# A change to a kernel

A Trainium2 kernel in Tile. Each change is traced through the code before it is run; then its result is given, and at the end why.

## The inputs

From the reference program:

~~~python
D_MODEL = 1024
BATCH = 1
SEQ = 512
DEPTH = 2
DEC_BATCH = 8
DEC_SEQ = 8
PAST_LEN = 4096
PAGE_SIZE = 128
N_AB = (DEPTH + 1) // 2
N_CD = DEPTH // 2
D_MIX = D_MODEL
EPS = 1e-6
GDN_HEADS = 4
GDN_DK = D_MODEL // 8
GDN_DV = D_MODEL // 8
GDN_CONV = 4
GDN_CHUNK = 64
D_A = GDN_HEADS * GDN_DV
D_QKV = GDN_HEADS * (2 * GDN_DK + GDN_DV)
SGU_CHUNK = 128
SGU_GROUPS = 4
D_B = D_MIX - D_A
SGU_GW = D_B // SGU_GROUPS
D_IN_AB = D_QKV + D_A + 2 * GDN_HEADS + 2 * D_B
AB_SPLITS = [D_QKV, D_QKV + D_A, D_QKV + D_A + GDN_HEADS, D_QKV + D_A + 2 * GDN_HEADS,
             D_QKV + D_A + 2 * GDN_HEADS + D_B]
POOL_WINDOWS = (2, 4, 8, 16)
POOL_GROUPS = len(POOL_WINDOWS)
D_C = D_MIX // 2
POOL_GW = D_C // POOL_GROUPS
POOL_BUF = max(POOL_WINDOWS) - 1
D_D = D_MIX - D_C
S5_GW = 16
S5_GROUPS = D_D // S5_GW
S5_STATE = 64
D_IN_CD = D_C + D_D
D_FF = 4 * D_MODEL
D_PLE = 256
kernel_name = 'hybrid_gdn_sgu_pool_s5_step'
_first_inputs = setup_inputs
~~~

The reference program's inputs, by name, type and shape:

~~~text
x_prompt: float32 [1, 512, 1024]
x_sample: float32 [8, 8, 1024]
state_conv: float32 [1, 8, 3, 1536]
state_delta: float32 [1, 8, 4, 128, 128]
state_pool: float32 [1, 8, 15, 512]
state_s5_re: float32 [1, 8, 32, 64]
state_s5_im: float32 [1, 8, 32, 64]
p_prompt: float32 [2, 1, 512, 256]
p_sample: float32 [2, 8, 8, 256]
norm_mix: float32 [2, 1024]
norm_ffn: float32 [2, 1024]
norm_pe: float32 [2, 1024]
norm_final: float32 [1024]
w_in_ab: float32 [1, 1024, 3080]
conv_qkv: float32 [1, 4, 1536]
a_log: float32 [1, 4]
dt_bias: float32 [1, 4]
norm_o: float32 [1, 128]
ln_v_gain: float32 [1, 512]
ln_v_bias: float32 [1, 512]
w_spatial: float32 [1, 4, 128, 128]
b_spatial: float32 [1, 4, 128]
w_out_ab: float32 [1, 1024, 1024]
w_in_cd: float32 [1, 1024, 1024]
w_pool: float32 [1, 4, 128, 128]
pool_scale: float32 [1, 512]
lam_re: float32 [1, 32, 64]
lam_im: float32 [1, 32, 64]
log_dt: float32 [1, 32]
b_re: float32 [1, 32, 64, 16]
b_im: float32 [1, 32, 64, 16]
c_re: float32 [1, 32, 16, 64]
c_im: float32 [1, 32, 16, 64]
d_skip: float32 [1, 512]
w_glu: float32 [1, 512, 512]
b_glu: float32 [1, 512]
w_out_cd: float32 [1, 1024, 1024]
w_ffn_up: float32 [2, 1024, 4096]
w_ffn_down: float32 [2, 4096, 1024]
w_pe_proj: float32 [2, 256, 1024]
w_pe_gate: float32 [2, 1024, 1024]
~~~

## The kernel

This version passes the check below. Parts that the changes do not touch are left out, as marked.

~~~python
import numpy as np
from contextlib import ExitStack, contextmanager, nullcontext
import concourse.bass as bass
import concourse.tile as tile
from concourse import mybir
F32 = mybir.dt.float32
F32R = mybir.dt.float32r
I32 = mybir.dt.int32
AF = mybir.ActivationFunctionType
ALU = mybir.AluOpType
PSUM = bass.MemoryType.PSUM
DRAM = bass.MemoryType.DRAM
MUL, ADD, SUB, MAX, MIN = ALU.mult, ALU.add, ALU.subtract, ALU.max, ALU.min
T = 576
HT = 288
KU = 4
NTS = [128, 603]
EPS = 1e-6
def last(gen):
    while True:
        try:
            next(gen)
        except StopIteration as e:
            return e.value
def f(ap):
    return ap.bitcast(F32)
def chain(*gens):
    for x in gens:
        yield from x
class Net:
    def __init__(self, tc, ctx, I, O):
        self.tc, self.nc, self.ctx, self.I, self.O = tc, tc.nc, ctx, I, O
        P = lambda name, bufs, **k: ctx.enter_context(tc.tile_pool(name=name, bufs=bufs, **k))
        self.keep = P("keep", 1)
        self.hp = P("hp", 10)
        self.xp = P("xp", 8)
        self.wp = P("wp", 3)
# ... lines 38 to 40 left out
        self.lo = nc.vector
        self.queue, self.share, self.ready = [], 1, []
        self.vec = self.keep.tile([128, I["vec"].shape[1]], F32, name="vec")
        self.ident = self.keep.tile([128, 128], F32, name="ident")
        self.ones = self.keep.tile([128, 128], F32, name="ones")
        self.epst = self.keep.tile([128, 1], F32, name="epst")
# ... lines 47 to 49 left out
    def banks(self, big, sm):
        pool = lambda n, b: self.tc.tile_pool(name=n, bufs=b, space=PSUM, reuse_waits="tile")
        with pool("sm", sm) as self.sm, pool("big", big) as self.big:
            yield
    def prime(self, ins=None):
        with self.tc.issue_after(ins.ins) if ins is not None else nullcontext():
            t = self.rp.tile([128, 1], F32, name="pr", tag="pr", bufs=1)
            self.nc.scalar.activation(t, self.epst, AF.Abs_reciprocal_sqrt)
    def unit(self, src, kt):
        if self.ready:
            return self.ready.pop(0)
        return self.split_unit(self.load_unit(src, kt))
    def load_unit(self, src, kt):
        raw = self.wp.tile([128, kt, 128], F32, name="wraw", tag="wraw", padded_shape=[128, KU, 128], bufs=4)
        self.last = self.nc.sync.dma_start(raw, src)
        self.flush(self.share)
        return raw
    def split_unit(self, raw):
        nc, kt = self.nc, raw.shape[1]
        ps = [128, KU, 128]
        hi = self.wp.tile([128, kt, 128], F32R, name="whi", tag="whi", padded_shape=ps)
        lo = self.wp.tile([128, kt, 128], F32R, name="wlo", tag="wlo", padded_shape=ps)
        nc.scalar.copy(hi, raw)
        self.lo.tensor_sub(lo, raw, f(hi))
        return hi, lo
    def later(self, out, src, axis, n):
        step = out.shape[axis] // n
        for k in range(n):
            s = (slice(None),) * axis + (slice(k * step, k * step + step),)
            self.queue.append((out[s], src[s]))
    def flush(self, n=None):
        for o, i in self.queue[:n]:
            self.late(o, i)
        del self.queue[:n]
    def late(self, out, src):
        with self.tc.issue_after(self.last.ins):
            return self.nc.sync.dma_start(out, src)
    def mm3(self, ps, hi, lo, x, start, stop, cs=(0, 1)):
        mm = self.nc.tensor.matmul
        xh, xl = x
        for c in cs:
            o = ps[:, c, 0:HT]
            s = slice(c * HT, (c + 1) * HT)
            mm(o, hi, xh[:, s], start=start, stop=False)
            mm(o, hi, xl[:, s], start=False, stop=False)
            self.pe_last = mm(o, lo, xh[:, s], start=False, stop=stop)
    def linear(self, src, xs, name="lin"):
        return last(self.pieces(src, xs, name))
    def pieces(self, src, xs, name="lin"):
        ps = self.big.tile([128, 2, 512], F32, name=name, tag="big")
        k, n = 0, len(xs)
        assert n == src.shape[1]
        for a in range(0, n, KU):
            kt = min(KU, n - a)
            hi, lo = self.unit(src[:, a:a + kt], kt)
            for j in range(kt):
                self.mm3(ps, hi[:, j, :], lo[:, j, :], xs[k], k == 0, k == n - 1)
                k += 1
            if k < n:
                yield
        return ps[:, :, 0:HT]
    def split(self, x, pool=None, tag="x"):
        pool = pool or self.xp
        hi = pool.tile([128, T], F32R, name=tag + "h", tag=tag + "h")
        lo = pool.tile([128, T], F32R, name=tag + "l", tag=tag + "l")
        self.nc.scalar.copy(hi, x)
        self.nc.vector.tensor_sub(lo, x, f(hi))
        return hi, lo
    def norm_begin(self):
        self.acc = None
        self.xs = []
    def norm_tile(self, h, g, square=True):
        nc = self.nc
        hi = self.xp.tile([128, T], F32R, name="xh", tag="xh")
        lo = self.xp.tile([128, T], F32R, name="xl", tag="xl")
        nc.scalar.activation(hi, h, AF.Copy, scale=g)
        nc.vector.scalar_tensor_tensor(lo, h, g, f(hi), op0=MUL, op1=SUB)
        self.xs.append((hi, lo))
        if square:
            self.square(h)
    def square(self, h):
        nc = self.nc
        if self.acc is None:
            self.acc = self.rp.tile([128, T], F32, name="acc", tag="acc", bufs=1)
            nc.scalar.square(self.acc, h)
        else:
            sq = self.tp.tile([128, T], F32, name="sq", tag="sq", bufs=2)
            nc.scalar.square(sq, h)
            nc.gpsimd.tensor_add(self.acc, self.acc, sq)
    def norm_end(self, *more):
        self._r, self._acc = None, [self.acc, *more]
        return self.xs
    @property
    def r(self):
        if self._r is None:
            with self.tc.high_priority():
                self._r = self.factor()
        return self._r
    @property
    def r3(self):
        return c3(self.r)
    def factor(self, n=1024):
        y = self.tp.tile([128, T], F32, name="ny", tag="nt", padded_shape=NTS)
        t = self.tp.tile([128, T], F32, name="nt", tag="nt", padded_shape=NTS)
        r = self.rp.tile([128, T], F32, name="r", tag="r", bufs=1)
        for c in range(2):
            self.half_factor(c, y, t, r, n)
        return r
    def half_factor(self, c, y, t, r, n=1024):
        nc = self.nc
        al = (0.5 / n) ** (1 / 3)
        s = slice(c * HT, (c + 1) * HT)
        ps = self.sm.tile([128, 512], F32, name="ss", tag="sm")
        pv = ps[:, 0:HT]
        for a in self._acc:
            mm = nc.tensor.matmul(pv, self.ones, a[:, s], start=a is self._acc[0], stop=a is self._acc[-1])
        est = nc.scalar.activation(y[:, s], pv, AF.Abs_reciprocal_sqrt, bias=self.epst, scale=1.0 / (n * al * al))
        nc.vector.scalar_tensor_tensor(t[:, s], y[:, s], -1.0, y[:, s], op0=MUL, op1=MUL)
        nc.vector.scalar_tensor_tensor(t[:, s], pv, n * EPS, t[:, s], op0=ADD, op1=MUL)
        nc.vector.scalar_tensor_tensor(r[:, s], t[:, s], 3.0 * n * al * al, y[:, s], op0=ADD, op1=MUL)
        return mm, est
    def t2(self, name="t", tag=None, bufs=None):
        return self.tp.tile([128, T], F32, name=name, tag=tag or name, bufs=bufs)
def c3(t):
    return t.rearrange("p (c n) -> p c n", c=2)
def ffn(N, h, xs, up, down, after, psrc, step=lambda: None):
    nc, tc = N.nc, N.tc
    with tc.tile_pool(name="hid", bufs=16, reuse_waits="tile") as hp, \
            tc.tile_pool(name="ft", bufs=2, reuse_waits="tile") as ft:
        for half in range(2):
            hid = []
            for m in range(16):
                ps = N.linear(up[half * 16 + m], xs, "up")
                a = ft.tile([128, T], F32, name="fa", tag="fa")
                nc.vector.tensor_mul(c3(a), ps, N.r3)
                s = ft.tile([128, T], F32, name="fs", tag="fs")
                nc.vector.scalar_tensor_tensor(s, a, 0.0, a, op0=MAX, op1=MUL)
                hid.append(N.split(s, hp, "hid"))
                if half and m == 0:
                    p = load_p(N, psrc)
                step()
            if half:
                N.norm_begin()
            for m in range(8):
                ps = N.linear(down[m][:, half * 16:half * 16 + 16], hid, "down")
                nc.vector.tensor_add(c3(h[m]), c3(h[m]), ps)
                if half:
                    after(m)
                step()
    return p
def load_p(N, src):
    p = [N.hp.tile([128, T], F32, name="p0", tag="h"), N.tp.tile([128, T], F32, name="p1", tag="nt", padded_shape=NTS)]
    for k in range(2):
        N.late(p[k], src[:, k])
    return p
def pe(N, h, xs, gate, proj, p, after, perm=False, finish=None):
    nc, tc = N.nc, N.tc
    with tc.tile_pool(name="pet", bufs=2, reuse_waits="tile") as pt:
        p = [N.split(x, pt, "p") for x in p]
        def gated(m):
            ps = N.linear(gate[m], xs, "gate")
            g = pt.tile([128, T], F32, name="pg", tag="pg")
            nc.vector.tensor_mul(c3(g), ps, N.r3)
            a = nc.scalar.activation(g, g, AF.Sigmoid)
            if m == 7:
                N.prime(a)
            return g
        def product(m):
            pp = N.linear(proj[m], p, "proj")
            q = pt.tile([128, T], F32, name="pq", tag="pq")
            nc.scalar.copy(c3(q), pp)
            return q
        for m in range(6 if finish else 8):
            if m:
                q = product(m)
                g = gated(m)
            else:
                g = gated(m)
                q = product(m)
            nc.vector.tensor_mul(g, g, q)
            if perm:
                o = N.hp.tile([128, T], F32, name="h", tag="h")
                v = lambda a: a.rearrange("p (n j) -> p j n", j=8)
                nc.vector.tensor_add(o.rearrange("p (j n) -> p j n", j=8), v(h[m]), v(g))
                h[m] = o
            else:
                nc.vector.tensor_add(h[m], h[m], g)
            after(m)
        if not finish:
            return
        r, fin = N.r, N.tp.tile([128, T], F32, name="fin", tag="nt", padded_shape=NTS)
        gs = [gated(m) for m in (6, 7)]
        ws = [N.unit(proj[m], 2) for m in (6, 7)]
        pp = [N.big.tile([128, 2, 512], F32, name="proj", tag="big") for _ in ws]
        sq = [pt.tile([128, T], F32, name="pq", tag="pq") for _ in ws]
        y = N.tp.tile([128, T], F32, name="ny", tag="nt", padded_shape=NTS)
        t = N.tp.tile([128, T], F32, name="nt", tag="nt", padded_shape=NTS)
        out = pt.tile([128, 8, T], F32, name="out", tag="out", bufs=1)
        N.norm_end(*sq)
        for c in range(2):
            s = slice(c * HT, c * HT + HT)
            for i in range(2):
                for k in range(2):
                    N.mm3(pp[i], ws[i][0][:, k], ws[i][1][:, k], p[k], k == 0, k == 1, (c,))
            for i in range(2):
                nc.vector.tensor_mul(gs[i][:, s], gs[i][:, s], pp[i][:, c, 0:HT])
                nc.vector.tensor_add(h[6 + i][:, s], h[6 + i][:, s], gs[i][:, s])
                (nc.vector if i else nc.gpsimd).tensor_mul(sq[i][:, s], h[6 + i][:, s], h[6 + i][:, s])
            N.half_factor(c, y, t, fin)
            finish(out, s, fin)
# ... lines 260 to 281 left out
SAMPLE = 14
EARLY = 6
HELD = 2
UM = 1
RATE2 = (2, 2, 1, 1)
def rsqrt_small(N, pool, x, n, name, y=None):
    nc = N.nc
    sh = [128] + list(x.shape[1:])
    if y is None:
        y = pool.tile(sh, F32, name=name + "y", tag="rsy")[:x.shape[0]]
        t = pool.tile(sh, F32, name=name + "t", tag="rst")[:x.shape[0]]
    else:
        t = pool.tile(sh, F32, name=name + "t", tag="rst")[128 - x.shape[0]:]
# ... lines 295 to 300 left out
def bc(ap, n, axis):
    sh = list(ap.shape)
    v = ap.unsqueeze(axis)
    sh.insert(axis, n)
    return v.to_broadcast(sh)
def layer0(N, h, xs, I, O, V, after):
    nc, tc = N.nc, N.tc
    ident, ones = N.ident, N.ones
    def mm(*a, **k):
        N.pe_last = nc.tensor.matmul(*a, **k)
    tr = nc.tensor.transpose
    with ExitStack() as ctx:
        P = lambda name, bufs, **k: ctx.enter_context(tc.tile_pool(name=name, bufs=bufs, reuse_waits="tile", **k))
# ... lines 314 to 316 left out
        def bank(name):
            return N.sm.tile([128, 512], F32, name=name, tag="sm")
        cst = k1.tile([128, C0_N], F32, name="cst")
# ... lines 320 to 326 left out
        hist = k1.tile([128, 12, 8, 3], F32, name="hist")
        ab = k1.tile([128, 2, 4], F32, name="ab")
        cbuf = k1.tile([128, 12, 9, 3], F32, name="cbuf")
        wba_r = k1.tile([128, 8, 8], F32, name="wba_r")
# ... lines 331 to 333 left out
        vt = [wk.tile([128, 512], F32, name="vt", tag=n) for n in ("Lt", "Lt", "TT", "TT", "Pm")]
        wsp = wk.tile([128, 4, 128], F32, name="wsp", tag="Er")
        wsps = wk.tile([64, 4, 64], F32, name="wsps", tag="D1", padded_shape=[64, 4, 128])
        lnb = wk.tile([128, 2, 512], F32, name="lnb", tag="S0")
        bsp = wk.tile([128, 4, 192], F32, name="bsp", tag="S0", padded_shape=[128, 4, 256])
        first = [N.pieces(I["wA"][20 + m], xs, "zv") for m in range(2)]
        for g in first:
            next(g)
        for m in range(4):
            ps = last(first[m]) if m < 2 else N.linear(I["wA"][20 + m], xs, "zv")
            for o, i in (((cst, I["c0"]), (N.ident, I["ident"])), ((lnb, I["lnb"]),), ((wsp, I["wsp"]), (wsps, I["wsps"])), ((bsp, I["bsp"]),))[m]:
                N.late(o, i)
            t = N.hp.tile([128, T], F32, name="gv", tag="h")
            if m < 2:
                nc.scalar.copy(c3(t), ps)
                gv.append(t)
                continue
            for g in gv if m == 2 else ():
                nc.vector.tensor_mul(g, g, N.r)
                nc.scalar.activation(g, g, AF.Gelu_apprx_tanh)
            nc.vector.tensor_mul(c3(t), ps, N.r3)
            nc.scalar.activation(t, t, AF.Gelu_apprx_tanh)
            gv.append(t)
        nc.gpsimd.tensor_mul(wsp, wsp, bc(tri, 4, 1))
        nc.gpsimd.tensor_mul(wsps, wsps, bc(tris, 4, 1))
        mv = sml.tile([128, 5, 2], F32, name="mv", tag="mv")
        nc.vector.memset(mv[:, 4], 1.0)
        for c in range(5):
            n = 128 if c < 4 else 64
            pv = bank("pvt")
            for m in range(4):
                tr(pv[:n, m * 128:m * 128 + 128], gv[m][:, c * 128:c * 128 + n], ident)
            nc.scalar.copy(vt[c][:n], pv[:n])
            st = sml.tile([128, 6], F32, name="st", tag="st")
            nc.vector.bn_stats(st[:n], vt[c][:n])
            nc.vector.bn_aggr(mv[:n, c], st[:n])
        rv = sml.tile([128, 5], F32, name="rv", tag="rv")
# ... lines 371 to 373 left out
        for c in range(5):
            n = 128 if c < 4 else 64
            nc.vector.tensor_scalar(vt[c][:n], vt[c][:n], mv[:n, c, 0:1], rv[:n, c:c + 1], op0=SUB, op1=MUL)
            nc.gpsimd.tensor_mul(vt[c][:n], vt[c][:n], lnb[:n, 0])
            nc.gpsimd.tensor_add(vt[c][:n], vt[c][:n], lnb[:n, 1])
# ... lines 379 to 383 left out
        def u_tile(m):
            ps = yield from N.pieces(I["wA"][16 + m], xs, "zu")
            t = N.tp.tile([128, T], F32, name="zut", tag="nt", padded_shape=NTS)
            nc.vector.tensor_mul(c3(t), ps, N.r3)
            nc.scalar.activation(t, t, AF.Gelu_apprx_tanh)
            nc.gpsimd.tensor_mul(gu[m], gu[m], t)
            yield
        def mix(m):
            pm = bank("pm")
            for c in range(4):
                mm(pm[:, c * 128:c * 128 + 128], vt[c][:, m * 128:m * 128 + 128], wsp[:, m], start=True, stop=True)
            ps_ = bank("pms")
            mm(ps_[:, 0:64], vt[4][:64, m * 128:m * 128 + 128], wsps[:, m], start=True, stop=True)
            ob = k1.tile([128, T], F32, name=f"gu{m}")
            gu.append(ob)
            nc.vector.tensor_add(by4(ob[:, 0:512]), by4(pm), bc(bsp[:, m, 0:128], 4, 1))
            nc.vector.tensor_add(ob[:, 512:576], ps_[:, 0:64], bsp[:, m, 128:192])
        wba_h = k1.tile([128, 8, 8], F32R, name="wba_h")
        wba_l = k1.tile([128, 8, 8], F32R, name="wba_l")
        nc.scalar.copy(wba_h, wba_r)
        nc.vector.tensor_sub(wba_l, wba_r, f(wba_h))
        ps = N.big.tile([128, 2, 512], F32, name="zba", tag="big")
        for k in range(8):
            N.mm3(ps[:8], wba_h[:, k], wba_l[:, k], xs[k], k == 0, k == 7)
        z8 = N.tp.tile([8, T], F32, name="z8", tag="nt", padded_shape=[8, 603])
        nc.vector.tensor_mul(c3(z8), ps[:8, :, 0:HT], c3(N.r[:8]))
        zt = bank("zt")
        for c in range(5):
            w = 128 if c < 4 else 64
            tr(zt[:w, c * 8:c * 8 + 8], z8[:, c * 128:c * 128 + w], ident[:8, :8])
        zba = k1.tile([128, 5, 8], F32, name="zba_t")
# ... lines 415 to 418 left out
        beta = k1.tile(sh, F32, name="beta")
        g = k1.tile(sh, F32, name="g")
        m1 = k1.tile(sh, F32, name="m1")
        m2 = k1.tile(sh, F32, name="m2")
        ea = k1.tile([128, 4], F32, name="ea")
# ... lines 424 to 439 left out
        gc = k1.tile(sh, F32, name="gc")
        ngc = k1.tile(sh, F32, name="ngc")
        negc = k1.tile(sh, F32, name="negc")
        tails = k1.tile([64, 4], F32, name="tails")
# ... lines 444 to 448 left out
        dk = k1.tile([128, 4, 4], F32, name="dk")
        egl = k1.tile([128, 4, 4], F32, name="egl")
# ... lines 451 to 460 left out
        Ers = k1.tile([128, 4, 64], F32, name="Ers")
        D1s = k1.tile([64, 4, 64], F32, name="D1s")
# ... lines 463 to 467 left out
        Mk = k1.tile([128, 1088], F32, name="Mk")
        nc.gpsimd.memset(Mk, 0.0)
        def conv(m, out):
            ps = yield from N.pieces(I["wA"][m], xs, "qkv")
            E = N.tp.tile([128, 603], F32, name="E", tag="nt")
            Y = N.tp.tile([128, 600], F32, name="Y", tag="nt", padded_shape=NTS)
# ... lines 474 to 491 left out
        dstate = k1.tile([128, 4, 128], F32, name="dstate")
        blkc = lambda c: slice(c * 128, c * 128 + 128)
        t88 = lambda a: a.rearrange("p (b t) -> p b t", t=8)
        def project(e, i):
            m, n = ((4 + e, "k"), (e, "q"), (8 + e, "v"))[i]
            if e >= 2:
                o = N.hp.tile([128, T], F32, name=n + "f", tag="h")
            else:
                o = wk.tile([128, T], F32, name=n + "f", tag=n + "f")
            yield from conv(m, o)
            kqv[e].append(o)
            yield
        kqv = [[] for _ in range(4)]
        skq = k1.tile([128, 4, 2, 64], F32, name="skq")
        kts = k1.tile([64, 4, 128], F32, name="kts")
        vs = k1.tile([64, 4, 128], F32, name="vs")
        ws = k1.tile([128, 2, 4], F32, name="ws")
        def inv8(Ls, TTs, P, nb):
            n = len(Ls)
            ld = sml.tile([128, 8, 8], F32, name="ld", tag="ld")[:P]
            pl = bank("pl")
            d4 = [P, 4, 8, 8]
            for i, L in enumerate(Ls):
                l4 = ld[:, 4 * i:4 * i + 4]
                nc.vector.reduce_sum(l4, L.rearrange("p c (b i) -> p c i b", i=8), axis=mybir.AxisListType.X)
                X = L.rearrange("p c n -> p (c n)")[:, 0:256]
# ... lines 518 to 522 left out
            t8 = sml.tile([128, 8, 8], F32, name="t8", tag="t8")[:P, 0:4 * n]
            u8 = sml.tile([128, 8, 8], F32, name="u8", tag="u8")[:P, 0:4 * n]
# ... lines 525 to 534 left out
        def pair(e0, kqv):
            H = range(2)
            es = slice(e0, e0 + 2)
            big = lambda n, **k: [wk.tile([128, 4, 128], F32, name=n, tag=n, **k) for _ in H]
# ... lines 539 to 550 left out
            ss = sml.tile([128, 2, 2, 5], F32, name="ss", tag="ss")
            nc.gpsimd.memset(ss, 0.0)
            kt = big("kt")
            for i in H:
# ... lines 555 to 557 left out
                junk = wk.tile([128, 128], F32, name="junk", tag="junk")
# ... lines 559 to 581 left out
            w = sml.tile([128, 2, 5], F32, name="w", tag="w")
# ... lines 583 to 600 left out
            sa = sml.tile([128, 2, 5], F32, name="sa", tag="sa")
            cq = sml.tile([128, 2, 5], F32, name="cq", tag="cq")
            def scales():
                ra = rsqrt_small(N, sml, ss, 20, "ra")
                nc.vector.scalar_tensor_tensor(sa, ra[:, :, 0], -1.0, ss[:, :, 0], op0=MUL, op1=MUL)
                nc.vector.tensor_scalar(cq, ra[:, :, 1], -128.0 ** -0.5, None, op0=MUL)
# ... lines 607 to 660 left out
            so = sml.tile([128, 2, 4], F32, name="so", tag="so")
            S = [None, None]
            for c in range(4):
                for i in H:
                    pc = bank("pc")
                    rhs = va[i][:, c]
                    if c:
                        rhs = wk.tile([128, 128], F32, name="rhs", tag="rhs")
# ... lines 669 to 671 left out
                    u = wk.tile([128, 128], F32, name="u", tag="u")
# ... lines 673 to 675 left out
                    else:
                        Sn = wk.tile([128, 128], F32, name="S", tag="S", bufs=4)
# ... lines 678 to 687 left out
                    junk = wk.tile([128, 128], F32, name="junk", tag="junk")
# ... lines 689 to 700 left out
        def sample():
# ... lines 702 to 707 left out
            Ls = k1.tile([64, 4, 64], F32, name="Ls")
# ... lines 709 to 722 left out
            Tt = k1.tile([64, 4, 64], F32, name="Tt")
# ... lines 724 to 726 left out
            t_ = wk.tile([64, 4, 128], F32, name="ts", tag="ts", bufs=1)
# ... lines 728 to 738 left out
            junk = wk.tile([128, 128], F32, name="junk", tag="junk")
            sos = k1.tile([128, 4], F32, name="sos")
# ... lines 741 to 743 left out
            for e in range(4):
# ... lines 745 to 747 left out
                for a in range(2):
                    pss = bank("pss")
                    um = wk.tile([64, 4, 128], F32, name="um", tag="um")
# ... lines 751 to 760 left out
            ro = sml.tile([128, 4], F32, name="ros", tag="ros")
# ... lines 762 to 764 left out
        def load_S0(e):
            S0 = wk.tile([128, 8, 128], F32, name="S0", tag="S0")
            nc.sync.dma_start(S0, I["S0"][:, e])
            return S0
        ohs = k1.tile([128, 4, 128], F32, name="ohs")
        nc.gpsimd.memset(ohs, 0.0)
        outs = {}
        def load_h(m):
            h[m] = N.hp.tile([128, T], F32, name="h", tag="h")
            nc.scalar.dma_start(h[m], I["xT"][:, m])
        def out_a(m):
            load_h(m)
            ps = yield from part_a(m)
            nc.vector.tensor_add(c3(h[m]), c3(h[m]), ps)
            yield
        def part_a(m):
            return (yield from N.pieces(I["wout0"][m][:, 0:4], obs, "outa"))
        obs, held = [], []
        def ahead():
            obs.extend(N.split(t) for t in gu)
            for m in range(8 - EARLY, 8 - EARLY + HELD):
                held.append((yield from part_a(m)))
                yield
        def advance(gens, work, rate, until=None):
            n, live, gens = 0, [], list(gens)
            while until in live if until and n else gens or live:
                while gens and gens[0][0] <= n:
                    live.append(gens.pop(0)[1])
                for x in list(live):
                    if next(x, live) is live:
                        live.remove(x)
                with tc.issue_after(N.pe_last.ins):
                    for _ in range(rate[n] if n < len(rate) else 0):
                        next(work, None)
                n += 1
        def gate_tile(e):
            ps = yield from N.pieces(I["wA"][12 + e], xs, "zg")
            s = N.hp.tile([128, T], F32, name="sg", tag="h")
            nc.vector.tensor_mul(c3(s), ps, N.r3)
            a = nc.scalar.activation(s, s, AF.Silu)
            if e == 3:
                N.prime(a)
            sg.append(s)
            yield
        def head_out(e, oh):
            po = bank("pot")
            for c in range(4):
                tr(po[:, c * 128:c * 128 + 128], oh[:, c], ident)
            oa = N.tp.tile([128, T], F32, name="oa", tag="nt", padded_shape=NTS)
            hi = N.xp.tile([128, T], F32R, name="xh", tag="xh")
            lo = N.xp.tile([128, T], F32R, name="xl", tag="xl")
            oas.append((hi, lo))
            gated(e, po, oa, slice(0, 512))
        def gated(e, po, oa, s):
            hi, lo = oas[e]
            nc.vector.scalar_tensor_tensor(oa[:, s], po, V("norm_o"), sg[e][:, s], op0=MUL, op1=MUL)
            nc.scalar.copy(hi[:, s], oa[:, s])
            nc.vector.tensor_sub(lo[:, s], oa[:, s], f(hi[:, s]))
        def head_sample():
            oa = N.tp.tile([128, T], F32, name="oa", tag="nt", padded_shape=NTS)
            for e in range(4):
                po = bank("pos")
                tr(po[:, 0:128], ohs[:, e], ident)
                gated(e, po[:, 64:128], oa, slice(512, 576))
        for m in range(4):
            mix(m)
        N.lo = nc.gpsimd
        first, second = pair(0, kqv[0:2]), pair(2, kqv[2:4])
        def until_decay(x):
            while next(x) != "decay":
                pass
# ... lines 836 to 847 left out
        for k, ps in enumerate(held):
# ... lines 849 to 855 left out
        N.lo = nc.vector
# ... lines 857 to 867 left out
TWO_PI = 2 * np.pi
# ... lines 869 to 871 left out
MAGIC = float(1.5 * 2 ** 23)
LN1 = 0.693359375
LN2 = float(np.log(2) - 0.693359375)
POOLED = 0
SHARE = 1
ORDER0 = "d0 d1 d2 c3 i0 d3 i1 s0 i2 i3 s1 c2 c1 c0".split()
ORDER = "w3 y0 w2 y1 w1 y2 y3 w0 y4 y5 o0 y6 y7 o1 o2 o3 o4 o5 o6 o7".split()
WINS = (2, 4, 8, 16)
def consts1():
    t = np.arange(16)
    return np.stack([1.0 / np.minimum(w, t + 1) for w in WINS]).astype(np.float32)
def s5_scratch(pool):
    t = lambda n, s: pool.tile(s, F32, name=n)
    return dict(W1=t("dW1", [128, 16, 2, 128]), CL=t("dCL", [128, 32, 128]), Z=t("dZ", [16, 32, 15, 16]),
                Tp=t("dTp", [128, 32, 128]), tab=t("dtab", [128, 3, 16, 64]), U=t("dU", [512, T]), Y=t("dY", [512, T]),
                lam=t("dlam", [128, 2, 16]))
def s5_pre(N, pool, I, D):
    nc = N.nc
    gp = nc.gpsimd
    mm, tr = nc.tensor.matmul, nc.tensor.transpose
    def tl(name, shape=(128, 16), **k):
        return pool.tile(list(shape), F32, name=name, **k)
# ... lines 894 to 896 left out
    dt, zr, zi, kk, ex, rho, rho8, t2 = (tl(n) for n in ("s5dt", "s5zr", "s5zi", "s5kk", "s5ex", "s5rho", "s5rho8", "s5t2"))
    vec = nc.vector
    def horner(o, x, cs):
        vec.tensor_scalar(o, x, float(cs[-1]), None, op0=MUL)
        for c in cs[-2::-1]:
            vec.scalar_tensor_tensor(o, o, float(c), x, op0=ADD, op1=MUL)
    def rint(o, x, s):
        vec.tensor_scalar(o, x, s, None, op0=MUL)
        vec.tensor_scalar(o, o, MAGIC, None, op0=ADD)
        vec.tensor_scalar(o, o, -MAGIC, None, op0=ADD)
# ... lines 907 to 923 left out
    def dbl(o, x):
        vec.scalar_tensor_tensor(o, x, 2.0, x, op0=ADD, op1=MUL)
# ... lines 926 to 933 left out
    ph = tl("s5ph", (128, 2, 16))
# ... lines 935 to 956 left out
    def unit_norm(v):
        nc.vector.tensor_mul(ta, v[:, 0], v[:, 0])
        nc.vector.tensor_mul(tb, v[:, 1], v[:, 1])
        nc.vector.tensor_add(ta, ta, tb)
        nc.vector.tensor_scalar(ta, ta, -0.5, 1.5, op0=MUL, op1=ADD)
        nc.vector.tensor_mul(v, v, bc(ta, 2, 1))
    def sq(o, v):
        nc.vector.tensor_mul(ta, v[:, 0], v[:, 0])
        nc.vector.tensor_mul(tb, v[:, 1], v[:, 1])
        nc.vector.scalar_tensor_tensor(o[:, 1], v[:, 0], 2.0, v[:, 1], op0=MUL, op1=MUL)
        nc.vector.tensor_sub(o[:, 0], ta, tb)
# ... lines 968 to 997 left out
    u1 = tl("s5u1", (128, 16, 32))
# ... lines 999 to 1027 left out
    for q in range(4):
# ... lines 1029 to 1032 left out
        WB = tl("s5WB", (128, 2, 4, 16, 8))
        CL = tl("s5CL", (128, 2, 4, 16, 8))
        x, y = tl("s5x", (128, 4, 16)), tl("s5y", (128, 4, 16))
        b16 = lambda v: bc(v[:, ps4], 16, 2)
        def cmul(o, a, l, conj):
            gp.tensor_mul(x, a[0], b16(l[0]))
            gp.tensor_mul(y, a[1], b16(l[1]))
            (gp.tensor_add if conj else gp.tensor_sub)(o[0], x, y)
            gp.tensor_mul(x, a[0], b16(l[1]))
            gp.tensor_mul(y, a[1], b16(l[0]))
            if conj:
                gp.tensor_sub(o[1], y, x)
            else:
                gp.tensor_add(o[1], x, y)
# ... lines 1047 to 1068 left out
        pk = N.sm.tile([128, 512], F32, name="s5pk", tag="sm")
# ... lines 1070 to 1076 left out
        for s in range(2):
            pw1 = N.sm.tile([128, 512], F32, name="s5pw1", tag="sm")
# ... lines 1079 to 1098 left out
def layer1(N, h, xs, I, O, V, D, after):
    nc, tc = N.nc, N.tc
    mm, tr = nc.tensor.matmul, nc.tensor.transpose
    with ExitStack() as ctx:
        P = lambda name, bufs, **k: ctx.enter_context(tc.tile_pool(name=name, bufs=bufs, reuse_waits="tile", **k))
# ... lines 1104 to 1106 left out
        def bank(name):
            return N.sm.tile([128, 512], F32, name=name, tag="sm")
        W1 = wk.tile([128, 16, 2, 128], F32, name="W1", tag="b16")
        CL = wk.tile([128, 32, 128], F32, name="CL", tag="b16")
        tab = k1.tile([128, 3, 16, 64], F32, name="tab")
        cosn, sinn, rho = tab[:, 0], tab[:, 1], tab[:, 2]
        lam8 = k1.tile([128, 2, 16], F32, name="lam8")
        hist = k1.tile([128, 4, 8, 15], F32, name="phist")
        rc = k1.tile([128, 4, 16], F32, name="rc")
        pst = k1.tile([128, 4, 9, 15], F32, name="pst")
        s0 = k1.tile([128, 2, 16, 8], F32, name="s0")
        s0x = k1.tile([128, 32, 8], F32, name="s0x")
        so = k1.tile([128, 2, 16, 9], F32, name="so")
        S = k1.tile([128, 32, 72], F32, name="S")
        U = k1.tile([128, 32, 72], F32, name="U")
        N.late(hist, I["phist"])
        N.late(rc, I["c1"])
        N.share = 2
# ... lines 1125 to 1131 left out
        def xd(m):
            ps = N.linear(I["wcd"][4 + m], xs, "xd")
            u = N.tp.tile([128, T], F32, name="u", tag="nt", padded_shape=NTS)
            nc.vector.tensor_mul(c3(u), ps, N.r3)
            nc.scalar.dma_start(D["U"][128 * m:128 * m + 128], u)
            nc.scalar.dma_start(U[:, 8 * m:8 * m + 8], Ud[:, 8 * m:8 * m + 8])
        q4 = lambda name: wk.tile([128, 1024], F32, name=name, tag="q4", bufs=4, padded_shape=[128, 2 * T]).rearrange(
            "p (g n) -> p g n", n=64)
        R, t1, t2 = [q4("R0"), q4("R1")], q4("rt1"), q4("rt2")
        Vs = k1.tile([128, 2, 16, 8], F32, name="Vs")
# ... lines 1142 to 1180 left out
        def xc(m):
            ps = N.linear(I["wcd"][m], xs, "xc")
            X = wk.tile([128, 711], F32, name="X", tag="X", bufs=3)
# ... lines 1184 to 1193 left out
            nc.scalar.copy(pst[:, m, 0], X[:, 512:527])
            nc.scalar.copy(pst[:, m, 1:9], xs_[:, :, 8:23])
            a, k = X, 1
            while k < WINS[m]:
                b = wk.tile([128, 711], F32, name="Wsum", tag="X", bufs=3)
                lo = 2 * k - 1
                (nc.gpsimd if m >= POOLED else nc.vector).tensor_add(b[:, lo:711], a[:, lo:711], a[:, lo - k:711 - k])
                a, k = b, 2 * k
            mt = k1.tile([128, T], F32, name="mt", tag="mt", bufs=4)
            mv = mt.rearrange("p (j n) -> p j n", n=72)
            ap = a[:, 15:527].rearrange("p (n j) -> p j n", j=8)
            as_ = a[:, 527:711].rearrange("p (b t) -> p t b", t=23)[:, 15:23]
            nc.vector.scalar_tensor_tensor(mv[:, :, 0:64], ap, 1.0 / WINS[m], xp, op0=MUL, op1=SUB)
            nc.vector.scalar_tensor_tensor(mv[:, :, 64:72], as_, 1.0 / WINS[m], xs_.rearrange("p b t -> p t b")[:, 15:23], op0=MUL, op1=SUB)
            hd = wk.tile([128, 16], F32, name="hd", tag="hd")
            nc.vector.tensor_mul(hd, a[:, 15:31], rc[:, m])
            nc.vector.tensor_sub(mv[:, :, 0:2], hd.rearrange("p (n j) -> p j n", j=8), xp[:, :, 0:2])
            mts[m] = mt
        for x in ORDER0:
# ... lines 1213 to 1217 left out
            elif k == "i":
                inputs(m)
                if m == 1:
                    N.share = SHARE
                    nc.gpsimd.tensor_copy(S[:, :, 64:72], s0x)
                if m == 3:
                    Tp = wk.tile([128, 32, 128], F32, name="Tp", tag="b16")
                    N.later(Tp, D["Tp"], 1, 8)
                    N.share = 2
            else:
                with tc.high_priority():
                    scan(m)
        nc.scalar.dma_start(O["pool"], pst)
        def wpool(m):
            ms = N.split(mts[m])
            ps = N.linear(I["wpool"][:, m:m + 1], [ms], "wpool")
            hi = N.xp.tile([128, T], F32R, name="och", tag="xh")
            lo = N.xp.tile([128, T], F32R, name="ocl", tag="xl")
            sc = V("pool_scale")[:, m:m + 1]
            nc.scalar.activation(c3(hi), ps, AF.Copy, scale=sc)
            nc.vector.scalar_tensor_tensor(c3(lo), ps, sc, c3(f(hi)), op0=MUL, op1=SUB)
            ocs[m] = hi, lo
        def outc(m):
            ps = yield from N.pieces(I["wout1"][m][:, 0:4], ocs, "outc")
            adds.append(nc.vector.tensor_add(c3(h[m]), c3(h[m]), ps))
            yield
        Yd = D["Y"].rearrange("(g c) (i n) -> (c i) g n", c=16, n=72)
        adds, ys, yf, Yt = [], [], [], []
        def py(b):
            if b % 2 == 0:
                Yt.append(wk.tile([128, T], F32, name="Y", tag="q4", bufs=4, padded_shape=[128, 2 * T]))
            ps = bank("py")
            with tc.issue_after(N.pe_last.ins):
                for k in range(4):
                    g = 4 * b + k
                    o = ps[:, 72 * k:72 * k + 72]
                    mm(o, Tp[:, g], U[:, g], start=True, stop=False)
                    pe_last = mm(o, CL[:, g], S[:, g], start=False, stop=True)
            N.pe_last = pe_last
            nc.scalar.copy(Yt[-1][:, 288 * (b % 2):288 * (b % 2) + 288], ps[:, 0:288])
            if b % 2:
                m = b // 2
                nc.sync.dma_start(Yd[:, 8 * m:8 * m + 8], Yt[-1].rearrange("p (g n) -> p g n", n=72))
        N.flush()
        for x in ORDER:
            k = x[0]
            if k == "y":
                py(int(x[1]))
            else:
                with tc.issue_after(N.pe_last.ins):
                    wpool(int(x[1])) if k == "w" else last(outc(int(x[1])))
        for m in range(4):
            with tc.issue_after(adds[min(7, 2 * m + 2)].ins):
                y = N.tp.tile([128, T], F32, name="yl", tag="nt", padded_shape=NTS)
                nc.sync.dma_start(y, D["Y"][128 * m:128 * m + 128])
                u = k1.tile([128, T], F32, name="u_", tag="mt", bufs=4)
                nc.sync.dma_start(u, D["U"][128 * m:128 * m + 128])
                nc.vector.scalar_tensor_tensor(u, u, V("d_skip")[:, m:m + 1], y, op0=MUL, op1=ADD)
            nc.scalar.activation(u, u, AF.Gelu_apprx_tanh)
            yf.append(u)
            hl = wk.tile([128, 2, T], F32R, name="yhl", tag="q4", bufs=4)
            nc.scalar.copy(hl[:, 0], u)
            dve = nc.vector.tensor_sub(hl[:, 1], u, f(hl[:, 0]))
            ys.append((hl[:, 0], hl[:, 1]))
        ods = []
        for m in range(4):
            ps = N.linear(I["wglu"][m], ys, "glu")
            s = N.tp.tile([128, T], F32, name="gs", tag="nt", padded_shape=NTS)
            a = nc.scalar.activation(c3(s), ps, AF.Sigmoid, bias=V("b_glu")[:, m:m + 1])
            if m == 3:
                N.prime(a)
            nc.vector.tensor_mul(s, s, yf[m])
            ods.append(N.split(s))
        with tc.issue_after(dve.ins):
            x2 = k1.tile([128, 16, 8], F32, name="x2")
# ... lines 1293 to 1298 left out
            nc.scalar.dma_start(O["s5o"], so)
        N.norm_begin()
        for m in range(8):
            ps = N.linear(I["wout1"][m][:, 4:8], ods, "outd")
            nc.vector.tensor_add(c3(h[m]), c3(h[m]), ps)
            after(m)
def wt(a):
    K, M = a.shape
    return np.ascontiguousarray(a.reshape(K // 128, 128, M // 128, 128).transpose(2, 1, 0, 3))
def ft(a):
    return np.ascontiguousarray(a.T.reshape(-1, 128, a.shape[0]).transpose(1, 0, 2))
def vt(a):
    return a.reshape(-1, 128).T
VEC = [("norm_mix0", 8), ("norm_mix1", 8), ("norm_ffn0", 8), ("norm_ffn1", 8), ("norm_pe0", 8), ("norm_pe1", 8),
       ("norm_final", 8), ("conv", 48), ("norm_o", 1), ("pool_scale", 4), ("d_skip", 4), ("b_glu", 4)]
PERM = np.arange(576).reshape(72, 8).T.reshape(-1)
def rep(a):
    return np.broadcast_to(a[None], (128,) + a.shape)
def prep(i):
    i = {k: np.asarray(v) for k, v in i.items()}
    d = {}
    cat = lambda a, b: np.concatenate([a.reshape(-1, a.shape[-1]), b.reshape(-1, b.shape[-1])], 0)
    d["xT"] = ft(cat(i["x_prompt"], i["x_sample"]))
    p = [cat(i["p_prompt"][l], i["p_sample"][l]) for l in range(2)]
    d["p0"], d["p1"] = ft(p[0]), ft(p[1][PERM])
    conv = i["conv_qkv"][0].reshape(4, 12, 128).transpose(2, 1, 0).reshape(128, 48)
    v = {"conv": conv, "norm_final": vt(i["norm_final"]), "norm_o": vt(i["norm_o"][0])}
# ... lines 1326 to 1330 left out
    for n, w in VEC:
        assert v[n].shape == (128, w), n
    d["vec"] = np.concatenate([v[n] for n, _ in VEC], 1)
    d["ident"] = np.eye(128, dtype=np.float32)
# ... lines 1335 to 1339 left out
    for l in range(2):
        d[f"up{l}"], d[f"down{l}"] = wt(i["w_ffn_up"][l]), wt(i["w_ffn_down"][l])
        d[f"gate{l}"], d[f"proj{l}"] = wt(i["w_pe_gate"][l]), wt(i["w_pe_proj"][l])
    d["c0"] = consts0()
# ... lines 1344 to 1349 left out
    d["wsps"] = np.tile(ws[:8, :, :8], (8, 1, 8))
    b = i["b_spatial"][0]
    d["bsp"] = rep(np.concatenate([b, np.tile(b[:, :8], (1, 8))], 1))
# ... lines 1353 to 1355 left out
    d["c1"] = rep(consts1())
    pair = lambda a: a.reshape((16, 2, 64) + a.shape[2:]).transpose((1, 2, 0) + tuple(range(3, a.ndim + 1))).reshape((128, 16) + a.shape[2:])
    dt = np.broadcast_to(i["log_dt"][0][:, None], (32, 64))
    d["s5p"] = np.stack([pair(i["lam_re"][0]), pair(i["lam_im"][0]), pair(dt)], 1)
    d["s5b"] = np.stack([pair(i["b_re"][0]), pair(i["b_im"][0])], 1)
    d["s5c"] = np.stack([pair(i[k][0].transpose(0, 2, 1)) for k in ("c_re", "c_im")], 1)
    d["s5s0"] = np.stack([pair(i[k][0].transpose(1, 2, 0)) for k in ("state_s5_re", "state_s5_im")], 1)
    d["s5s0x"] = np.stack([i[k][0].transpose(2, 1, 0) for k in ("state_s5_re", "state_s5_im")]).reshape(128, 32, 8)
    return {k: np.ascontiguousarray(a) for k, a in d.items()}
OUTS = dict(y=(128, 8, T), sgv_p=(128, 512), sgv_s=(64, 512), conv=(128, 12, 9, 3), delta_p=(128, 4, 128),
            delta_s=(128, 4, 8, 128), pool=(128, 4, 9, 15), s5o=(128, 2, 16, 9))
POOLED_Y = (1, 3, 5)
def trunk(tc, I, O):
    with ExitStack() as ctx:
        N = Net(tc, ctx, I, O)
# ... lines 1371 to 1375 left out
        V = lambda n: N.vec[:, off[n][0]:off[n][0] + off[n][1]]
        col = lambda n, m: V(n)[:, m:m + 1]
        D = s5_scratch(ctx.enter_context(tc.tile_pool(name="dram", bufs=1, space=DRAM)))
        N.prime()
        nc.sync.dma_start(N.vec, I["vec"])
        h, raw = [], []
        for k in range(8):
            t = N.hp.tile([128, T], F32, name="h", tag="h")
            nc.sync.dma_start(t, I["xT"][:, k])
            h.append(t)
            if k % 2 == 0:
                a = k // KU * KU
                raw.append(N.load_unit(I["wA"][20 + k // 2 % 2][:, a:a + KU], KU))
        with N.banks(2, 4):
            N.norm_begin()
            acc = N.rp.tile([128, T], F32, name="acc2", tag="r", bufs=1)
            for k in range(8):
                N.norm_tile(h[k], col("norm_mix0", k), False)
                if k % 2 == 0:
                    N.ready.append(N.split_unit(raw[k // 2]))
                if k >= 3:
                    N.square(h[k - 3])
            N.square(h[5])
            for k in range(6, 8):
                sq = acc if k == 6 else N.tp.tile([128, T], F32, name="sq", tag="sq", bufs=2)
                nc.vector.tensor_mul(sq, h[k], h[k])
            nc.vector.tensor_add(acc, acc, sq)
            xs = N.norm_end(acc)
            layer0(N, h, xs, I, O, V, lambda m: N.norm_tile(h[m], col("norm_ffn0", m)))
        ctx.enter_context(N.banks(3, 2))
        xs = N.norm_end()
        with tc.tile_pool(name="s5pre", bufs=1, reuse_waits="tile") as pool:
            pre = s5_pre(N, pool, I, D)
            p = ffn(N, h, xs, I["up0"], I["down0"], lambda m: N.norm_tile(h[m], col("norm_pe0", m)), I["p0"],
                    lambda: (next(pre, None), next(pre, None)))
            for _ in pre:
                pass
        xs = N.norm_end()
        N.norm_begin()
        pe(N, h, xs, I["gate0"], I["proj0"], p, lambda m: N.norm_tile(h[m], col("norm_mix1", m)), True)
        xs = N.norm_end()
        layer1(N, h, xs, I, O, V, D, lambda m: N.norm_tile(h[m], col("norm_ffn1", m)))
        xs = N.norm_end()
        p = ffn(N, h, xs, I["up1"], I["down1"], lambda m: N.norm_tile(h[m], col("norm_pe1", m)), I["p1"])
        xs = N.norm_end()
        N.norm_begin()
        gain = lambda m: col("norm_final", m)
        def scaled(m):
            N.square(h[m])
            nc.scalar.activation(h[m], h[m], AF.Copy, scale=gain(m))
        def finish(out, s, r):
            for m in range(8):
                if m >= 6:
                    nc.vector.scalar_tensor_tensor(out[:, m, s], h[m][:, s], gain(m), r[:, s], op0=MUL, op1=MUL)
                else:
                    (nc.gpsimd if m in POOLED_Y else nc.vector).tensor_mul(out[:, m, s], h[m][:, s], r[:, s])
                if m % 2:
                    nc.sync.dma_start(O["y"][:, m - 1:m + 1, s], out[:, m - 1:m + 1, s])
        pe(N, h, xs, I["gate1"], I["proj1"], p, scaled, finish=finish)
def kernel(**inputs):
    import concourse.bacc as bacc
    from concourse.bass_utils import run_bass_kernel_spmd
    nc = bacc.Bacc("TRN2", target_bir_lowering=False, num_devices=1)
    arrays = prep(inputs)
    I = {k: nc.dram_tensor("in_" + k, a.shape, mybir.dt.from_np(a.dtype), kind="ExternalInput").ap() for k, a in arrays.items()}
    O = {k: nc.dram_tensor("out_" + k, s, F32, kind="ExternalOutput").ap() for k, s in OUTS.items()}
    with tile.TileContext(nc, schedule_with_timeline_sim=True) as tc:
        trunk(tc, I, O)
    r = run_bass_kernel_spmd(nc, [{"in_" + k: a for k, a in arrays.items()}], core_ids=[0]).results[0]
# ... lines 1445 to 1447 left out
    conv = r["conv"].transpose(2, 3, 1, 0).reshape(9, 3, 1536)
    pool = r["pool"].transpose(2, 3, 1, 0).reshape(9, 15, 512)
    s5 = r["s5o"].reshape(2, 64, 2, 16, 9).transpose(2, 4, 3, 0, 1).reshape(2, 9, 32, 64)
    out = (y[:512].reshape(1, 512, 1024), y[512:].reshape(8, 8, 1024),
           conv[None, :1], r["delta_p"].transpose(1, 0, 2)[None, None], r["sgv_p"][None, None], pool[None, :1],
           s5[0][None, :1], s5[1][None, :1],
           conv[None, 1:], r["delta_s"].transpose(2, 1, 0, 3)[None], r["sgv_s"].reshape(1, 8, 8, 512), pool[None, 1:],
           s5[0][None, 1:], s5[1][None, 1:])
    return tuple(np.ascontiguousarray(a) for a in out)
~~~

## The check

Each version is built for the chip and then run in the instruction-level simulator with its race detector on. The run must end, and the outputs must be finite and agree with the reference within bounds. A version can fail by a data race, a semaphore race, a deadlock, NaN or inf, wrong values, a read of memory that it has not written, or a refusal by the build. The simulator fills memory that was never written with NaN and refuses most reads of bytes that still belong to an earlier tile. Tile gives a tile its slot at its first write; tiles of one tag take their slots in the order in which the code first writes them, while other ready work may be reordered; a deadlock over slots is found when the kernel is built.

## Change 1, to the kernel above

~~~diff
--- before.py
+++ after.py
@@ -15,6 +15,7 @@
 HT = 288
 KU = 4
 NTS = [128, 603]
+QRAW, QSUM, PLAIN = 8, 4, 2
 EPS = 1e-6
 def last(gen):
     while True:
@@ -108,6 +109,45 @@
             if k < n:
                 yield
         return ps[:, :, 0:HT]
+    def quad_pools(self, pool):
+        self.qp = pool
+    def quad_units(self, s1, s2):
+        nc = self.nc
+        ps = [128, KU, 128]
+        n = s1.shape[1] // 2
+        raws = []
+        for s, a in ((s2, n), (s1, 0), (s2, 0), (s1, n)):
+            raw = self.qp.tile(ps, F32, name="qraw", tag="qraw", bufs=QRAW)
+            self.last = nc.sync.dma_start(raw, s[:, a:a + n])
+            self.flush(self.share)
+            raws.append(raw)
+        a22, a11, a21, a12 = raws
+        def add(a, b):
+            o = self.qp.tile(ps, F32, name="qsum", tag="qsum", bufs=QSUM)
+            nc.gpsimd.tensor_add(o, a, b)
+            return o
+        u1 = add(a21, a22)
+        u2 = add(u1, a11)
+        u3 = add(a11, a21)
+        u4 = add(u2, a12)
+        return a22, a11, u2, a12, u3, u1, u4
+    def quad(self, s1, s2, B):
+        al = self.big.tile([128, 2, 512], F32, name="qa", tag="big")
+        be = self.big.tile([128, 2, 512], F32, name="qb", tag="big")
+        X, Y, Z, V = al[:, 0, 0:HT], al[:, 1, 0:HT], be[:, 0, 0:HT], be[:, 1, 0:HT]
+        mm = self.nc.tensor.matmul
+        us = self.quad_units(s1, s2)
+        plan = ((V, 0, "t4", True, True), (X, 1, "b11", True, False), (Y, 2, "t2", True, False), (X, 3, "b21", False, True),
+                (Y, 4, "t3", False, True), (Z, 5, "t1", True, False), (Z, 6, "b22", False, True))
+        for o, i, b, first, end in plan:
+            hi, lo = self.split_unit(us[i])
+            n = len(B[b])
+            for k in range(n):
+                xh, xl = B[b][k]
+                mm(o, hi[:, k], xh, start=first and k == 0, stop=False, skip_group_check=True)
+                mm(o, hi[:, k], xl, start=False, stop=False, skip_group_check=True)
+                self.pe_last = mm(o, lo[:, k], xh, start=False, stop=k == n - 1, skip_group_check=True)
+            yield o
     def split(self, x, pool=None, tag="x"):
         pool = pool or self.xp
         hi = pool.tile([128, T], F32R, name=tag + "h", tag=tag + "h")
@@ -196,6 +236,84 @@
                 if half:
                     after(m)
                 step()
+    return p
+def ffn_quad(N, h, xs, up, down, after, psrc, gain):
+    nc, tc = N.nc, N.tc
+    with tc.tile_pool(name="qw", bufs=2, reuse_waits="tile") as qp, \
+            tc.tile_pool(name="hid", bufs=8, reuse_waits="tile") as hp, \
+            tc.tile_pool(name="ft", bufs=2, reuse_waits="tile") as ft:
+        N.quad_pools(qp)
+        lo, hi = slice(0, HT), slice(HT, T)
+        B = {n: [] for n in ("b11", "b21", "b22", "t1", "t2", "t3", "t4")}
+        def operands(k):
+            b = ft.tile([128, T], F32, name="qb", tag="fa")
+            nc.scalar.activation(b[:, lo], h[k][:, hi], AF.Copy, scale=gain(k))
+            nc.scalar.activation(b[:, hi], h[k + 4][:, hi], AF.Copy, scale=gain(k + 4))
+            p = ft.tile([128, T], F32, name="qt", tag="fs")
+            q = ft.tile([128, T], F32, name="qt", tag="fs")
+            stt = nc.vector.scalar_tensor_tensor
+            stt(p[:, lo], h[k][:, lo], gain(k), b[:, lo], op0=MUL, op1=SUB)
+            nc.vector.tensor_sub(p[:, hi], b[:, lo], b[:, hi])
+            nc.vector.tensor_add(q[:, lo], b[:, hi], p[:, lo])
+            stt(q[:, hi], h[k + 4][:, lo], gain(k + 4), q[:, lo], op0=MUL, op1=SUB)
+            ph, pl = N.split(p, qp, "qx")
+            qh, ql = N.split(q, qp, "qx")
+            cut = lambda t, s: (t[0][:, s], t[1][:, s])
+            for n, t, s in (("b11", xs[k], lo), ("b21", xs[k + 4], lo), ("b22", xs[k + 4], hi), ("t1", (ph, pl), lo),
+                            ("t3", (ph, pl), hi), ("t2", (qh, ql), lo), ("t4", (qh, ql), hi)):
+                B[n].append(cut(t, s))
+        def plain(m):
+            ps = N.linear(up[m], xs, "up")
+            a = ft.tile([128, T], F32, name="fa", tag="fa")
+            nc.vector.tensor_mul(c3(a), ps, N.r3)
+            s = ft.tile([128, T], F32, name="fs", tag="fs")
+            nc.vector.scalar_tensor_tensor(s, a, 0.0, a, op0=MAX, op1=MUL)
+            return N.split(s, hp, "hid")
+        def pair(m):
+            s = ft.tile([128, 3, HT], F32, name="qs", tag="qs")
+            a = ft.tile([128, T], F32, name="fa", tag="fa")
+            b = ft.tile([128, T], F32, name="fb", tag="fs")
+            g = N.quad(up[m], up[m + 1], B)
+            V, X = next(g), next(g)
+            nc.scalar.copy(s[:, 0], X)
+            Y = next(g)
+            nc.vector.tensor_sub(s[:, 1], s[:, 0], Y)
+            next(g)
+            nc.scalar.activation(a[:, lo], X, AF.Relu)
+            next(g)
+            nc.vector.tensor_sub(s[:, 2], s[:, 0], Y)
+            nc.vector.tensor_sub(b[:, lo], V, s[:, 2])
+            Z = next(g)
+            nc.vector.scalar_tensor_tensor(b[:, hi], Z, -1.0, s[:, 2], op0=MUL, op1=SUB)
+            nc.vector.scalar_tensor_tensor(b, b, 0.0, b, op0=MAX, op1=MUL)
+            nc.gpsimd.tensor_mul(b, b, r2)
+            next(g)
+            nc.vector.tensor_add(a[:, hi], Z, s[:, 1])
+            nc.scalar.activation(a[:, hi], a[:, hi], AF.Relu)
+            nc.scalar.square(a, a)
+            nc.gpsimd.tensor_mul(a, a, r2)
+            return [N.split(a, hp, "hid"), N.split(b, hp, "hid")]
+        for q in range(4):
+            hid = []
+            for j in range(4):
+                m = 8 * q + 2 * j
+                if q == 0 and j < PLAIN:
+                    hid += [plain(m), plain(m + 1)]
+                    if j == 0:
+                        r2 = ft.tile([128, T], F32, name="r2", tag="r2", bufs=1)
+                        nc.gpsimd.tensor_mul(r2, N.r, N.r)
+                        for k in range(4):
+                            operands(k)
+                else:
+                    hid += pair(m)
+            if q == 3:
+                p = load_p(N, psrc)
+                N.norm_begin()
+            for m in range(8):
+                ps = N.linear(down[m][:, q * 8:q * 8 + 8], hid, "down")
+                nc.vector.tensor_add(c3(h[m]), c3(h[m]), ps)
+                if q == 3:
+                    after(m)
     return p
 def load_p(N, src):
     p = [N.hp.tile([128, T], F32, name="p0", tag="h"), N.tp.tile([128, T], F32, name="p1", tag="nt", padded_shape=NTS)]
@@ -1416,7 +1534,8 @@
         xs = N.norm_end()
         layer1(N, h, xs, I, O, V, D, lambda m: N.norm_tile(h[m], col("norm_ffn1", m)))
         xs = N.norm_end()
-        p = ffn(N, h, xs, I["up1"], I["down1"], lambda m: N.norm_tile(h[m], col("norm_pe1", m)), I["p1"])
+        p = ffn_quad(N, h, xs, I["up1"], I["down1"], lambda m: N.norm_tile(h[m], col("norm_pe1", m)), I["p1"],
+                     lambda m: col("norm_ffn1", m))
         xs = N.norm_end()
         N.norm_begin()
         gain = lambda m: col("norm_final", m)
~~~

### Trace

1. Diff in order.
- Constants `QRAW, QSUM, PLAIN = 8, 4, 2`.
- `Net.quad_pools` stores a pool. `quad_units` loads four `qraw` tiles [128,4,128] by the sync queue and forms four `qsum` tiles on GpSimd.
- `Net.quad` takes two `big` PSUM tiles (two banks each) and runs seven products as a generator with `skip_group_check=True`.
- `ffn_quad` opens pools `qw` (bufs=2), `hid` (bufs=8) and `ft` (bufs=2). It adds tags `qxh`, `qxl`, `qs` and `r2`, plus functions `operands`, `plain` and `pair`, and ends with four quarters of down projection.
- `trunk` calls `ffn_quad` in place of the second `ffn`, passing `norm_ffn1` as gain.

2. Shapes in `quad_units`. `up[m]` is [128, 8, 128], so `n = s1.shape[1] // 2` = 4 and each raw is [128, 4, 128], 2048 bytes a partition. Each `B[b]` is appended to by `operands(k)` for k = 0..3, so it has length 4, and `hi[:, k]` for k = 0..3 stays in range. Each operand is a 288-column slice. The shapes match.

3. Do the seven products give the right sums? Write b11 for the low half of rows k, b12 for the high half of rows k, b21 and b22 for rows k+4. In `operands`, `b[:, lo]` is b12 and `b[:, hi]` is b22. Then p low = b11 - b12 (up to rounding), p high = b12 - b22, q low = b22 + b11 - b12, and q high = b21 - q low. The weights, with a1* from `s1` and a2* from `s2`, are u1 = a21+a22, u2 = u1+a11, u3 = a11+a21, u4 = u2+a12.
X starts as a11·b11, which is copied to `s[:, 0]`, and a12·b21 is then added: C11 is right. Y = u2·t2, so `s[:, 1]` = a11b11 - u2t2.
With t3 = b12-b22, Y becomes u2t2 + u3t3, and `s[:, 2]` = a11b11 - u2t2 - u3t3. V = a22·t4. C21 = V - s2 = a22(b21-b22-b11+b12) - a11b11 + u2(b22+b11-b12) + u3(b12-b22).
The coefficient of a22: b21 - b22 - b11 + b12 + b22 + b11 - b12 = b21. Of a21: b22+b11-b12+b12-b22 = b11. Of a11: -b11+b22+b11-b12+b12-b22 = 0. So C21 holds.
Z = u1·t1 with t1 = b11-b12, and C22 = -Z - s2 = -(a21+a22)(b11-b12) - a11b11 + u2t2 + u3t3. a22: -b11+b12+b22+b11-b12 = b22. a21: -b11+b12+b11 = b12. a11: 0. Right.
Finally Z + u4·b22 + s1: a11: b22+b11-b22-b11+b12 = b12. a12: b22. a21 and a22: b11-b12+b22-b22-b11+b12 = 0. C12 holds. The algebra is sound.

4. Generator trips: `V, X = next(g), next(g)` consumes two, `Y` three, a bare `next(g)` four (X += u[3]·b21), a bare one five (Y += u3·t3), `Z` six, the last seven. The plan has seven entries, so no StopIteration.

5. PSUM. `al` is [128, 2, 512] fp32, so X is in one 2 KiB bank and Y in the other; Z and V are likewise in separate banks. One start per region: V, X, Y, Z once each, with `first and k == 0`. Does reading X between its two products hurt the accumulation? The Trainium skill's PSUM page says Vector and Scalar accesses do not alter the has_written bits and that a synchronised read of a partial sum is allowed, so the second product accumulates. `N.banks(3, 2)` gives three `big` slots; a pair takes two, with `be` first written by V and `al` next, and both are released by reads in the same `pair`. The following pair can proceed as they retire.

6. Operand legality. `tensor_sub(s[:, 1], s[:, 0], Y)` and the other Vector instructions in `pair` each take at most one PSUM input. GpSimd works only on `b`, `a`, `r2`, `N.r` and raw weights, all SBUF. Matmul operands are F32R tiles from `split`, `split_unit` or `xs`.

7. Slots of `qraw` and `qsum`: four raws per pair against 8 slots, four sums against 4 slots. Each is read by adds or `split_unit` inside its own pair, so a new pair's first sum waits only for the previous pair's u1, which is read at plan entry five and needs nothing of the new pair. This closes.

8. Slots of `qxh` and `qxl`. `ph, pl = N.split(p, qp, "qx")` and `qh, ql = N.split(q, qp, "qx")` call `pool.tile(..., tag=tag + "h")` with no `bufs`, so the pool's default applies: `tc.tile_pool(name="qw", bufs=2, ...)`. `for k in range(4): operands(k)` makes two splits a trip. Trip k=0: `ph`0 and `qh`0 take both `qxh` slots. Trip k=1: `ph`1 is the third tile of the tag. By k=3 there are eight tiles under `qxh` and eight under `qxl`, for two slots each.
Are the early ones finished with by then? `B[n].append(cut(t, s))` keeps slices of all of them in t1, t2, t3 and t4, and `quad` reads `B[b][k]` for k = 0..3 in every pair, from q=0, j=2 to q=3, j=3. That is 14 pairs. So the release of `ph`0 depends on the last pair's matmuls.

9. Can anything break the wait? `nc.scalar.copy(hi, x)` for `ph`1 needs a slot of `qxh`, hence the last reader of `ph`0, a matmul of plan entry `t1` or `t3` in the final pair. The very first pair's entry `(V, 0, "t4", ...)` reads k=1, which needs `qh`1, behind `ph`1 in the same tag. PE matmuls of the final pair follow the first pair in order, and the down projection of quarter 0 needs that pair's `hid`. So `ph`1 waits for the last pair, and every pair waits for `qh`1. The cycle is independent of schedule; no reordering supplies a third slot.

10. Remaining places. `hid` (8 slots) holds exactly one quarter: 2 plains × 2 + 2 pairs × 2 = 8, then 4 × 2. `operands` uses one `fa` and two `fs`, within 2. Old `xs` tiles have their last reads in the q=3 pairs, before `after(m)` writes new `xh`. Space: `hid` shrinks from 16 to 8 pairs of tiles (36,864 bytes saved) while `qw` adds 16,384 + 8,192 + 9,216 = 33,792 bytes; `ft` adds `qs` 6,912 and `r2` 2,304, so the net growth over the former `ffn` is about 6 KiB. The pool sum cannot be formed with `__init__` partly left out, but layer pools are closed by then.

11. Weighing. Arithmetic, PSUM groups and other tags hold. The `qx` tags have eight long-lived tiles for two slots, certain on every schedule and met when the slots are allocated at build. The forecast is a deadlock over slots.

Verdict before the run: it deadlocks (chance of passing: 3 in 100).

### Result

The version deadlocked.

~~~text
DeadlockException: Deadlock detected!
Tile qxh_11759 (needed by I-11761, InstTensorCopy from kernel.py::155) is waiting for a slot of tag 'qxh' (without tag= or offset=, a tile's tag is its name) of pool 'qw' (bufs=2); all of that tag's slots are held by qxh_11742, qxh_11746.
Tile wraw_12370 (needed by I-12371, InstDMACopy from kernel.py::65) is waiting for a slot of tag 'wraw' (without tag= or offset=, a tile's tag is its name) of pool 'wp' (bufs=4); all of that tag's slots are held by wraw_12246, wraw_12276, wraw_12308, wraw_12338.
Tile qt_11770 (needed by I-11772, InstTensorScalarPtr from kernel.py::255) is waiting for a slot of tag 'fs' of pool 'ft' (bufs=2); all of that tag's slots are held by qt_11753, qt_11754.
Tile fa_11862 (needed by I-11863, InstTensorTensor from kernel.py::268) is waiting for a slot of tag 'fa' (without tag= or offset=, a tile's tag is its name) of pool 'ft' (bufs=2); all of that tag's slots are held by qb_11767, qb_11784.
Tile qraw_12752 (needed by I-12753, InstDMACopy from kernel.py::121) is waiting for a slot of tag 'qraw' (without tag= or offset=, a tile's tag is its name) of pool 'qw' (bufs=8); all of that tag's slots are held by qraw_11950, qraw_12097, qraw_12099, qraw_12101, qraw_12103, qraw_12746, qraw_12748, qraw_12750.
Tile qa_11942 (needed by I-11980, InstMatmult from kernel.py::147) is waiting for a slot of tag 'big' of pool 'big' (bufs=3); all of that tag's slots are held by qb_11943, up_11801, up_11870.
Tile whi_12010 (needed by I-12012, InstTensorCopy from kernel.py::73) is waiting for a slot of tag 'whi' (without tag= or offset=, a tile's tag is its name) of pool 'wp' (bufs=3); all of that tag's slots are held by whi_11960, whi_11976, whi_11993.
Tile qsum_12107 (needed by I-12108, InstTensorTensor from kernel.py::127) is waiting for a slot of tag 'qsum' (without tag= or offset=, a tile's tag is its name) of pool 'qw' (bufs=4); all of that tag's slots are held by qsum_11952, qsum_11956, qsum_11958, qsum_12105.
[cut]
~~~

## Trying a fix

Steps 8 and 9 hold: `qxh_11759` waits at line 155 on `qw` (bufs=2), held by `qxh_11742` and `qxh_11746`. `operands` keeps eight tiles per `qx` tag, so `qw` needs eight. That adds 27,648 bytes a partition; step 10's count omits it, so `QRAW` must shrink.

~~~diff
--- before.py
+++ after.py
@@ -16,5 +16,5 @@
 KU = 4
 NTS = [128, 603]
-QRAW, QSUM, PLAIN = 8, 4, 2
+QRAW, QSUM, PLAIN = 4, 4, 2
 EPS = 1e-6
 def last(gen):
@@ -240,5 +240,5 @@
 def ffn_quad(N, h, xs, up, down, after, psrc, gain):
     nc, tc = N.nc, N.tc
-    with tc.tile_pool(name="qw", bufs=2, reuse_waits="tile") as qp, \
+    with tc.tile_pool(name="qw", bufs=8, reuse_waits="tile") as qp, \
             tc.tile_pool(name="hid", bufs=8, reuse_waits="tile") as hp, \
             tc.tile_pool(name="ft", bufs=2, reuse_waits="tile") as ft:
~~~

Eight slots hold every `qx` tile; `qraw` and `qsum` keep their explicit counts. Four raws make one pair, and their releases depend on that pair only. Local pools now total 108,544 bytes. The printed tiles of `layer1` take about 109,000 beside the same base, with `b16` needing at least two slots, so space likely suffices. The risk is a left-out pool size or a later fault in `pair` that the deadlock hid. Chance of passing: 83 in 100.

The patched version passed the check.

The run confirms that eight slots per `qx` tag break the cycle and that the pools fit with four raws; the patched version was not run on a chip. The patch cures the fault. It gives up room to load a second pair's raws ahead. "so `QRAW` must shrink" is not shown: the `QRAW` line was not tested alone, and it rests on a base total partly in left-out lines.

## Why change 1 failed

A tag has as many slots as its `bufs`, or its pool's where the call gives none, as in `split`, and a tile keeps its slot until its last reader. The code and the message bear this out. Before the change, `ffn` kept sixteen split tiles per `hid` tag in a pool with `bufs=16`, so its list of long-lived operands fitted.

On a chip. The build stops while the instructions are being ordered, so no program exists and nothing reaches a chip.

The trace in hindsight. Step 8 decided it, and step 9 closed the cycle. Recounted: 14 pairs, third tile at k = 1, 16,384 + 8,192 + 9,216 = 33,792 and a net growth of 6,144 bytes all hold for change 1 as written, as does the algebra of step 3.

Step 6 is short by one entry: GpSimd also works on the `qsum` tiles, since `add` writes them and reads u1 and u2. They are in SBUF too, so its conclusion stands.

Step 7 slips once. A new pair's first sum does not wait only for u1: u2 is last read earlier, by the u4 add and at `(Y, 2, "t2", True, False)`, and any freed slot of the tag will do. The message agrees: the `qsum` holders are 11952, 11956, 11958 and 12105, so the first pair's second sum is likely the one already released, with the next pair's first sum in its slot. The conclusion of step 7, that this closes, stands. Step 9 likewise names only the last reader of `ph`0, where the slot of `qh`0 would serve `ph`1 as well; both are held into the final pair, so the cycle stands.

Step 10 left open whether all pools fit, because part of the total is left out. The passing run settles it for the patched version, with `QRAW` at 4; it does not tell whether 8 would also fit. That run, with the same products and GpSimd sums, supports steps 3 to 6 in the simulator.

To carry over. When a change keeps slices of split tiles in a list that later loops read, count the tiles written under each tag while the first is still to be read, and compare with the `bufs` of the pool passed in, which a helper such as `split` takes by default.
